# Two-layer transformer trunk with gated mixing, retention and gated feed-forward

A Trainium2 kernel in Tile, and a series of changes to it. Each change is traced through the code, then its result is given.

The kernel runs 288 token columns through a pooled mixing layer, a retention layer and two gated feed-forward blocks. Weights arrive as chunks of eight 128 by 128 blocks through three raw slots; ScalarE writes the F32R high part of each chunk, VectorE the remainder, and mm3 issues three matmuls per block into PSUM banks. product walks the output columns, and after every block tick advances generators on named sides, which interleave evacuation, norm statistics and the retention work of units with the matmul stream. Each retention head leaves four rhi and four rlo tiles in the eight-slot tags of hid1, and out_part multiplies them by ret_out. Tile orders engines by data dependences and gives slots out in the order of first writes.

## The inputs

The reference program's inputs, by name, type and shape:

~~~text
x_prompt: float32 [1, 256, 2048]
x_sample: float32 [8, 4, 2048]
state_pool: float32 [1, 8, 15, 1024]
state_ret: float32 [1, 8, 8, 256, 512]
state_conv: float32 [2, 8, 2, 5632]
w_mix_in: float32 [1, 2048, 3072]
w_pool_grp: float32 [1, 4, 256, 256]
pool_scale: float32 [1, 1024]
w_spatial: float32 [1, 4, 128, 128]
b_spatial: float32 [1, 4, 128]
sgu_norm_g: float32 [1, 1024]
sgu_norm_b: float32 [1, 1024]
w_mix_out: float32 [1, 2048, 2048]
w_q: float32 [1, 2048, 2048]
w_k: float32 [1, 2048, 2048]
w_v: float32 [1, 2048, 4096]
w_g: float32 [1, 2048, 4096]
ret_norm_g: float32 [1, 8, 512]
w_ret_out: float32 [1, 4096, 2048]
norm_mix_pre: float32 [2, 2048]
norm_mix_post: float32 [2, 2048]
norm_ffn_pre: float32 [2, 2048]
norm_ffn_post: float32 [2, 2048]
w_ffn_gate: float32 [2, 2048, 5632]
w_ffn_up: float32 [2, 2048, 5632]
w_dconv: float32 [2, 3, 5632]
b_dconv: float32 [2, 5632]
w_ffn_down: float32 [2, 5632, 2048]
~~~

## The kernel

This version passes the check below. Parts that the changes do not touch are left out, as marked.

~~~python
from contextlib import ExitStack
import numpy as np
import concourse.bass as bass
import concourse.tile as tile
from concourse import mybir
from concourse._compat import with_exitstack
F32 = mybir.dt.float32
F32R = mybir.dt.float32r
AF = mybir.ActivationFunctionType
ALU = mybir.AluOpType
D = 2048
KT = D // 128
SEQ = 256
NB = 8
DS = 4
NS = NB * DS
T = SEQ + NS
PAST = 2048
DFF = 5632
FT = DFF // 128
GRP = 11
HEADS = 8
EPS = 1e-6
WINDOWS = (2, 4, 8, 16)
PB = 15
CH = 8
HEAD = 6
TAIL = ((0, 1, 1), (1, 1, 0), (2, 2, 1), (4, 1, 0), (5, 2, 1), (7, 1, 0), (8, 1, 0), (9, 2, 1), (11, 1, 0), (12, 1, 1), (13, 2, 0), (15, 1, 0))
VEC = {}
def _vec_layout():
    n = 0
    for name, cols in (
        ("pre_mix0", KT), ("post_mix0", KT), ("pre_ffn0", KT), ("post_ffn0", KT),
        ("pre_mix1", KT), ("post_mix1", KT), ("pre_ffn1", KT), ("post_ffn1", KT),
        ("pool_scale", 8), ("conv0", 3 * FT), ("conv1", 3 * FT), ("bconv0", FT), ("bconv1", FT),
        ("gn", 32),
    ):
        VEC[name] = n
        n += cols
    return n
NVEC = _vec_layout()
C_ID = 0
C_INV = 128
C_MEO = C_INV + 64
C_AB = C_MEO + 2
C_SGM = C_AB + 2
NCONST = C_SGM + 32
H_DM = 0
H_SM = 256
H_XI = 288
H_ZS = 320
H_ZP = 352
NHC = 354
def shape_constants():
# ... lines 55 to 60 left out
    pos = np.concatenate([np.arange(SEQ), np.tile(PAST + np.arange(DS), NB)]).astype(f)
    ang = (pos[None, :] * inv[:, None]).astype(f).astype(np.float64)
    rot = np.stack([np.cos(ang), np.sin(ang)]).astype(f)
    for gi, w in enumerate(WINDOWS):
        c[:, C_INV + 16 * gi:C_INV + 16 * gi + 16] = 1.0 / np.minimum(np.arange(16) + 1, w)
    r = np.arange(128)
    c[:, C_MEO:C_MEO + 2] = (r[:, None] // DS % 2 == np.arange(2)[None, :])
    c[:, C_AB] = r % 32 // 8 == 2
    c[:, C_AB + 1] = np.choose(r % 32 // 8, (1, 1, -1, 0))
    j = np.arange(32)
    c[:32, C_SGM:C_SGM + 32] = (j[:, None] // DS == j[None, :] // DS) & (j[None, :] >= j[:, None])
    lg = np.log1p(-np.exp2(-5.0 - np.arange(HEADS))).astype(f).astype(np.float64)
    hc = np.zeros((HEADS, 128, NHC), f)
    jj = np.arange(128)[:, None]
    ii = np.arange(256)[None, :]
    part = r[:, None] % 32 // 8
    jrow = (8 * (r // 32) + r % 8)[:, None]
    i32 = np.arange(32)[None, :]
    for h in range(HEADS):
        dd = ii - jj
        hc[h, :, H_DM:H_DM + 256] = np.where(dd >= 0, np.exp(lg[h] * np.maximum(dd, 0)), 0.0) / 16.0
        ds_ = i32 - jrow
        ok = (ds_ >= 0) & (i32 // DS == jrow // DS) & (part < 3)
        hc[h, :, H_SM:H_SM + 32] = np.where(ok, np.exp(lg[h] * np.maximum(ds_, 0)), 0.0) / 16.0
        hc[h, :, H_XI:H_XI + 32] = np.exp(lg[h] * (i32 % DS + 1.0))
        hc[h, :, H_ZS:H_ZS + 32] = np.exp(lg[h] * (DS - 1.0 - i32 % DS)) / 16.0
        for jt in range(2):
            hc[h, :, H_ZP + jt] = np.exp(lg[h] * (255.0 - (128 * jt + np.arange(128)))) / 16.0
    g4 = [float(f(np.exp(lg[h] * DS))) for h in range(HEADS)]
    return c, rot, hc, g4
@with_exitstack
def trunk(ctx: ExitStack, tc: tile.TileContext, i, o, g4, order):
    nc = tc.nc
    V, A, G, PE = nc.vector, nc.scalar, nc.gpsimd, nc.tensor
    const = ctx.enter_context(tc.tile_pool(name="const", bufs=1))
    act = ctx.enter_context(tc.tile_pool(name="act", bufs=1))
    wraw = ctx.enter_context(tc.tile_pool(name="wraw", bufs=3))
    wsp = ctx.enter_context(tc.tile_pool(name="wsp", bufs=4))
    tmp = ctx.enter_context(tc.tile_pool(name="tmp", bufs=3))
    psum = ctx.enter_context(tc.tile_pool(name="psum", bufs=8, space=bass.MemoryType.PSUM))
    NCHUNK = i["w"].shape[0]
    chunks, raws = {}, {}
    state = {"loaded": 0, "hi": 0, "lo": 0, "next": 0}
    def load_chunk():
        c = state["loaded"]
        raw = wraw.tile([128, CH * 128], F32, tag="raw", name=f"raw{c}")
        nc.sync.dma_start(out=raw, in_=i["w"][c])
        raws[c] = raw
        state["loaded"] += 1
    def hi_chunk():
        c = state["hi"]
        hi = wsp.tile([128, CH * 128], F32R, tag="hi", name=f"whi{c}")
        lo = wsp.tile([128, CH * 128], F32R, tag="lo", name=f"wlo{c}")
        for a, b in ((0, 512), (512, 1024)) if c == 0 else ((0, 1024),):
            A.copy(hi[:, a:b], raws[c][:, a:b])
        chunks[c] = (hi, lo)
        state["hi"] += 1
    def lo_chunk():
        c = state["lo"]
        hi, lo = chunks[c]
        raw = raws.pop(c)
        for a, b in ((0, 512), (512, 1024)) if c == 0 else ((0, 1024),):
            V.tensor_tensor(lo[:, a:b], raw[:, a:b], hi[:, a:b].bitcast(F32), op=ALU.subtract)
        state["lo"] += 1
    def prefetch(loads, his, los):
        while state["loaded"] < min(loads, NCHUNK):
            load_chunk()
        while state["hi"] < min(his, NCHUNK):
            hi_chunk()
        while state["lo"] < min(los, NCHUNK):
            lo_chunk()
    def block(mat, kt, nt):
        n = state["next"]
        state["next"] += 1
        order.append((mat, kt, nt))
        c, b = divmod(n, CH)
        if b == 0:
            chunks.pop(c - 1, None)
        prefetch(c + 1, c + 1, c + 1)
        if b == 1:
# ... lines 141 to 146 left out
    def side(name, gen):
        sides[name][0].append(gen)
        if name == "evac" and len(sides[name][0]) == 1 and sides[name][1] == 0:
            step(name)
    def step(name):
        q = sides[name]
        while q[0]:
            try:
                q[1] = next(q[0][0])
                return True
            except StopIteration:
                q[0].pop(0)
        q[1] = 0
        return False
    def tick():
        for name, q in sides.items():
            if q[1] > 0:
                q[1] -= 1
            elif q[0]:
                step(name)
    def drain(*names):
        for name in names:
            while step(name):
                pass
    def mm3(ps, mat, kt, nt, rhs, start, stop, defer=None):
        wh, wl = block(mat, kt, nt)
        xh, xl = rhs
        PE.matmul(ps, wh, xh, start=start, stop=False)
        if defer is None:
            PE.matmul(ps, wh, xl, start=False, stop=False)
        else:
            defer.append(lambda: PE.matmul(ps, wh, xl, start=False, stop=False))
        PE.matmul(ps, wl, xh, start=False, stop=stop)
        tick()
    def bank(name):
        return psum.tile([128, 512], F32, tag="ps", name=name)
    def product(nts, kts, rhs, evac, first=0, prep=None, begin=None):
        head = nts[:first]
        ps = [bank("acc_h")[:, 0:T] for _ in head]
        for kk, kt in enumerate(kts):
            if prep is not None:
                prep(kk)
            low = [] if kk == 0 else None
            for j, (m_, n) in enumerate(head):
                mm3(ps[j], m_, kt, n, rhs[kt], kk == 0, kk == len(kts) - 1, low)
            for f in low or ():
                f()
        gap = min(8, len(kts) // 2)
        for j in range(len(head)):
            side("evac", evacuate(evac, j, ps[j], gap))
        for j in range(len(head), len(nts)):
            m_, n = nts[j]
            p = bank("acc_n")[:, 0:T]
            if begin is not None:
                begin(j)
            for kk, kt in enumerate(kts):
                mm3(p, m_, kt, n, rhs[kt], kk == 0, kk == len(kts) - 1)
            side("evac", evacuate(evac, j, p, gap))
        drain("evac")
    def evacuate(evac, j, p, gap):
        evac(j, p)
        yield gap
    xbuf = act.tile([128, KT, T], F32, tag="x", name="xbuf")
    x = [xbuf[:, k, :] for k in range(KT)]
    hh = [act.tile([128, T], F32R, tag=f"hh{k}", name=f"hh{k}") for k in range(KT)]
    hl = [act.tile([128, T], F32R, tag=f"hl{k}", name=f"hl{k}") for k in range(KT)]
    hs = {k: (hh[k], hl[k]) for k in range(KT)}
    mbuf = act.tile([128, KT * T], F32, tag="m", name="mbuf")
    m = mbuf.rearrange("p (k t) -> p k t", t=T)
    ALLK = list(range(KT))
    vec = const.tile([128, NVEC], F32, tag="vec", name="vec")
    cst = const.tile([128, NCONST], F32, tag="cst", name="cst")
    xr = i["x"].rearrange("k p t -> p k t")
    A.dma_start(out=vec[:, 0:KT], in_=i["vec"][:, 0:KT])
    for k0, k1 in ((0, 1), (1, 2), (2, 4), (4, 8), (8, 12), (12, 16)):
        nc.sync.dma_start(out=xbuf[:, k0:k1, :], in_=xr[:, k0:k1, :])
        load_chunk()
    nc.sync.dma_start(out=cst, in_=i["cst"])
    nc.sync.dma_start(out=vec[:, KT:], in_=i["vec"][:, KT:])
    ident = cst[:, C_ID:C_ID + 128]
    ones = const.tile([128, 128], F32, tag="ones", name="ones")
    V.memset(ones, 1.0)
    mhalf = const.tile([128, 4], F32, tag="mhalf", name="mhalf")
    V.memset(mhalf, -0.5)
    first = const.tile([128, 4], F32, tag="first", name="first")
    A.activation(first, mhalf, AF.Square)
    wz = const.tile([128, 128], F32R, tag="wz", name="wz")
    V.memset(wz.bitcast(F32), 0.0)
    def keep_warm(n):
        w = bank("warm")
        zeros = bass.AP(tensor=wz.tensor, offset=wz.offset, ap=[list(wz.ap[0]), [0, 4], [1, 128]])
        for _ in range(n):
            PE.matmul(w, wz, zeros, start=True, stop=True)
    def col(name, k):
        c = VEC[name] + k
        return vec[:, c:c + 1]
    BUFS = {"t": 4, "t2": 2, "gl": 4, "sq": 1}
    def t288(name, tag="t"):
        return tmp.tile([128, T], F32, tag=tag, name=name, bufs=BUFS[tag])
    def rms_stat(parts, between=None):
        ps = bank("st_ps")
        zeros = wz.bitcast(F32)
        PE.matmul(ps[0:96, 0:6], zeros[:, 0:96], zeros[:, 0:6], start=True, stop=False)
        for n, sq in enumerate(parts):
            if n and between:
                between()
            for t in range(3):
                PE.matmul(ps[0:96, 2 * t:2 * t + 2], sq[:, 96 * t:96 * t + 96], ones[:, 0:2],
                          start=False, stop=n == len(parts) - 1 and t == 2)
        ms = tmp.tile([96, 3], F32, tag="ms", name="ms")
        V.tensor_scalar(ms, ps[0:96, 0:6].rearrange("p (t c) -> p t c", c=2)[:, :, 0], 1.0 / D, EPS, op0=ALU.mult, op1=ALU.add)
        rs = tmp.tile([96, 3], F32, tag="rs", name="rs")
        G.tensor_tensor(rs, ms, mhalf[0:96, 0:3], op=ALU.pow)
        return rs
    def rms_bcast(rs):
        pb = bank("rb_ps")
        for t in range(3):
            r = rs[:, t:t + 1]
            r = bass.AP(tensor=r.tensor, offset=r.offset, ap=[list(r.ap[0]), [0, 128]])
            PE.matmul(pb[:, 96 * t:96 * t + 96], r, ident[0:96, 0:96], start=True, stop=True)
        return pb[:, 0:T]
    def square_add(sq, src, k):
        if k == 0:
            A.activation(sq, src, AF.Square)
        else:
            s = t288("sqt", tag="t2")
            A.activation(s, src, AF.Square)
            G.tensor_tensor(sq, sq, s, op=ALU.add)
    def split_to(hi, lo, src):
        A.copy(hi, src)
        yield 2
        V.tensor_tensor(lo, src, hi.bitcast(F32), op=ALU.subtract)
    def rb_side(sq, box):
        rs = rms_stat([sq])
        yield 4
        pb = rms_bcast(rs)
        rb = tmp.tile([128, T], F32, tag="rb", name="rb", bufs=1)
        V.tensor_copy(rb, pb)
        box.append(rb)
    def entry(gain, update, ahead):
        sq = t288("sq2", tag="sq")
        box = []
        done = [0]
        def upto(n):
            while done[0] < min(n, KT + 2):
                k = done[0]
                if k < KT:
                    update(k)
                if 1 <= k <= KT:
                    A.activation(hh[k - 1], x[k - 1], AF.Copy, scale=col(gain, k - 1))
                    square_add(sq, x[k - 1], k - 1)
                if k >= 2:
                    V.scalar_tensor_tensor(hl[k - 2], x[k - 2], col(gain, k - 2), hh[k - 2].bitcast(F32),
                                           op0=ALU.mult, op1=ALU.subtract)
                done[0] += 1
                if done[0] == KT + 2:
                    side("fast", late(rb_side(sq, box)))
        def late(g):
            yield 5
            yield from g
        def prep(kk):
            upto(kk + 3 + ahead)
        return prep, box
    def post_stat(parts, fill=None):
        drain("late")
        rs = rms_stat(parts, fill[0] if fill else lambda: keep_warm(3))
        if fill:
            fill[1]()
        else:
            keep_warm(5)
        pb = rms_bcast(rs)
        keep_warm(7)
        return pb
    def post_update(pb):
        def update(k):
            t = t288("pn")
            V.tensor_tensor(t, m[:, k, :], pb, op=ALU.mult)
            (V if k < 2 or k % 2 else G).tensor_tensor(x[k], x[k], t, op=ALU.add)
        return update
    def add_out(first, parts=None, gain=None):
        def evac(j, ps):
            if parts is None:
                if first:
                    A.copy(m[:, j, :], ps)
                else:
                    V.tensor_tensor(m[:, j, :], m[:, j, :], ps, op=ALU.add)
                return
            if not first:
                V.tensor_tensor(m[:, j, :], m[:, j, :], ps, op=ALU.add)
                ps = m[:, j, :]
            side("late", squared(j, ps))
        def squared(j, ps):
            if j < KT - 1:
                yield 1
            if j == 0:
                parts.append(t288("sqm", tag="sq"))
                A.activation(parts[0], ps, AF.Square)
            elif j < KT - 1:
                square_add(parts[0], ps, j)
            else:
                s = t288("sqt", tag="t2")
                A.activation(s, ps, AF.Square)
                parts.append(s)
            A.activation(m[:, j, :], ps, AF.Copy, scale=col(gain, j))
        return evac
    def layer_norm_rstd(mv, n):
        ve = tmp.tile([128, 1], F32, tag="ve", name="ve")
        V.tensor_scalar(ve[0:n], mv[0:n, 1:2], EPS, None, op0=ALU.add)
        r = tmp.tile([128, 1], F32, tag="lr", name="lr")
        G.tensor_tensor(r[0:n], ve[0:n], mhalf[0:n, 0:1], op=ALU.pow)
        return r
    with ExitStack() as l0:
        p0 = l0.enter_context(tc.tile_pool(name="p0", bufs=1))
        hid = l0.enter_context(tc.tile_pool(name="hid0", bufs=16))
        prep, rbox = entry("pre_mix0", lambda k: prefetch(3, (k + 1) // 3, k // 3), 2)
        keep_warm(11)
        sgg = p0.tile([128, 1024], F32, tag="sgb", name="sgg")
        bsb = mbuf[:, 3 * 1024:3 * 1024 + 4 * T].rearrange("p (h t) -> p h t", t=T)
        wst = p0.tile([128, 4, 128], F32, tag="wst", name="wst")
        wsd = p0.tile([128, 4, 32], F32, tag="wsd", name="wsd")
        pst = p0.tile([128, 8, NB + 1, PB], F32, tag="pst", name="pst")
        EW = PB + SEQ + NB * (PB + DS)
        exts = [p0.tile([128, EW], F32, tag=f"ext{e}", name=f"ext{e}") for e in range(2)]
# ... lines 370 to 392 left out
            def later():
                yield 4
                pt = bank("vt_ps")
                for tt in range(2):
                    PE.transpose(pt[:, 128 * tt:128 * tt + 128], gv[:, 128 * tt:128 * tt + 128], ident)
                PE.transpose(pt[0:32, 256:384], gv[:, 256:288], ident)
                A.copy(vtok[:, 0:2, 128 * j:128 * j + 128], pt[:, 0:256].rearrange("p (t d) -> p t d", d=128))
                A.copy(vtok[0:32, 2, 128 * j:128 * j + 128], pt[0:32, 256:384])
                if j == 7:
                    side("slow", v_norm())
            side("fast", later())
        def v_norm():
            for t, n in ((0, 128), (1, 128), (2, 32)):
                mv = tmp.tile([128, 2], F32, tag="mv", name="mv")
                st = tmp.tile([128, 2, 6], F32, tag="bst", name="bst")
# ... lines 408 to 413 left out
                nm = tmp.tile([128, 1], F32, tag="nm", name="nm")
# ... lines 415 to 419 left out
            sgb = p0.tile([128, 1024], F32, tag="sgb", name="sgb")
# ... lines 421 to 429 left out
        def evac_a(j, ps):
# ... lines 431 to 440 left out
            while st_ < w:
                dst = p0.tile([128, EW], F32, tag="dbl", name="dbl", bufs=2)
# ... lines 443 to 449 left out
        def pooled(j, src, ex, exs):
# ... lines 451 to 458 left out
            e16 = tmp.tile([128, 16], F32, tag="e16", name="e16")
            V.tensor_tensor(e16, src[:, PB:PB + 16], cst[:, C_INV + 16 * gi:C_INV + 16 * gi + 16], op=ALU.mult)
            V.tensor_tensor(d[:, 0:16], e16, ex[:, PB:PB + 16], op=ALU.subtract)
            hi = hid.tile([128, T], F32R, tag="hi", name=f"dhi{j}")
            lo = hid.tile([128, T], F32R, tag="lo", name=f"dlo{j}")
# ... lines 464 to 467 left out
        def mix(j):
            yield 3
            h = j // 2
            while not mixed.get("v"):
                assert step("slow") or mixed.get("v")
            pm = bank("mix_ps")
            for cc in range(2):
                PE.matmul(pm[:, 128 * cc:128 * cc + 128], vtok[:, cc, 128 * j:128 * j + 128], wst[:, h, :], start=True, stop=True)
            PE.matmul(pm[:, SEQ:T], vtok[:, 2, 128 * j:128 * j + 128], wsd[:, h, :], start=True, stop=True)
            b = t288("bm")
            V.tensor_tensor(b, pm[:, 0:T], bsb[:, h, :], op=ALU.add)
            mixed[j] = b
        def evac_u(j, ps):
            t = t288("zt")
            V.tensor_tensor(t, ps, rbox[0], op=ALU.mult)
            u = t288("gu", tag="gl")
            A.activation(u, t, AF.Gelu_apprx_tanh)
            b = mixed.pop(j)
            hi = hid.tile([128, T], F32R, tag="hi", name=f"bhi{j}")
            lo = hid.tile([128, T], F32R, tag="lo", name=f"blo{j}")
            osp[8 + j] = (hi, lo)
            side("late", gated(u, b, hi, lo))
        def gated(u, b, hi, lo):
            yield 2
            V.tensor_tensor(u, u, b, op=ALU.mult)
            yield from split_to(hi, lo, u)
        def evac_mix(j, ps):
            (evac_v, evac_a, evac_u)[j // 8](j % 8, ps)
        def begin_mix(j):
            if j >= 16:
                side("fast", mix(j - 16))
        product([("mix_in", n) for n in list(range(16, 24)) + list(range(16))], ALLK, hs, evac_mix,
                first=HEAD - 1, prep=prep, begin=begin_mix)
        def evac_grp(j, ps):
            sc = col("pool_scale", j)
            hi = hid.tile([128, T], F32R, tag="hi", name=f"ahi{j}")
            lo = hid.tile([128, T], F32R, tag="lo", name=f"alo{j}")
            A.activation(hi, ps, AF.Copy, scale=sc)
            V.scalar_tensor_tensor(lo, ps, sc, hi.bitcast(F32), op0=ALU.mult, op1=ALU.subtract)
            osp[j] = (hi, lo)
# ... lines 508 to 516 left out
    def ffn(l, pb):
        with ExitStack() as s:
            pf = s.enter_context(tc.tile_pool(name=f"pf{l}", bufs=1))
            hid = s.enter_context(tc.tile_pool(name=f"hidf{l}", bufs=GRP + 3))
            prep, rbox = entry(f"pre_ffn{l}", post_update(pb), 2)
            cs = pf.tile([128, FT, NB, 2], F32, tag="cs", name="cs")
            co = pf.tile([128, FT, NB + 1, 2], F32, tag="co", name="co")
            EW = 2 + SEQ + NB * (2 + DS)
            W = EW - 2
            exts = [pf.tile([128, EW], F32, tag=f"ext{e}", name=f"fext{e}") for e in range(3)]
# ... lines 527 to 530 left out
            def evac_gate(f, ps):
# ... lines 532 to 540 left out
                c = pf.tile([128, W], F32, tag="cv", name="cv", bufs=3)
                def w(t):
                    return col(f"conv{l}", t * FT + f)
# ... lines 544 to 552 left out
            def evac_up(f, ps):
                t = t288("ut")
                V.tensor_tensor(t, ps, rbox[0], op=ALU.mult)
                hi = hid.tile([128, T], F32R, tag="hi", name=f"fhi{f}")
                lo = hid.tile([128, T], F32R, tag="lo", name=f"flo{f}")
                hsp[f] = (hi, lo)
                side("late", gated(t, gl.pop(f), hi, lo))
            def gated(t, g, hi, lo):
                yield 2
                V.tensor_tensor(t, t, g, op=ALU.mult)
                yield from split_to(hi, lo, t)
            def pairs(fs, first=0, prep=None):
                product([(f"{w}{l}", f) for f in fs for w in ("gate", "up")], ALLK, hs,
                        lambda j, ps: (evac_gate, evac_up)[j % 2](fs[j // 2], ps), first=first, prep=prep)
            NG = FT // GRP
            parts = []
            for g in range(NG):
# ... lines 570 to 576 left out
                drain("late")
                product([(f"down{l}", n) for n in ALLK], fs, hsp, add_out(g == 0, parts if g == NG - 1 else None, f"post_ffn{l}"),
                        first=4 if g == NG - 1 else 0)
            G.dma_start(out=o["conv"][l], in_=co)
            return post_stat(parts)
    pb = ffn(0, pb)
    with ExitStack() as l1:
        hid = l1.enter_context(tc.tile_pool(name="hid1", bufs=8))
        p1 = l1.enter_context(tc.tile_pool(name="p1", bufs=1))
        prep, rbox = entry("pre_mix1", post_update(pb), 2)
        cosr = p1.tile([128, T], F32, tag="cosr", name="cosr")
        sinr = p1.tile([128, T], F32, tag="sinr", name="sinr")
        nc.sync.dma_start(out=cosr, in_=i["rot"][0])
        nc.sync.dma_start(out=sinr, in_=i["rot"][1])
        qpads = []
        for e in range(2):
            qp = p1.tile([128, 2, 256], F32, tag=f"qpad{e}", name=f"qpad{e}")
            G.memset(qp, 0.0)
            qpads.append(qp)
        kst = p1.tile([128, 2, 128], F32R, tag="kst", name="kst")
        kd = p1.tile([128, 2, 128], F32, tag="kd", name="kd")
        vsts = [p1.tile([128, 128], F32R, tag=f"vst{e}", name=f"vst{e}") for e in range(4)]
        s2w = [p1.tile([128, 128], F32R, tag=f"s2w{e}", name=f"s2w{e}") for e in range(2)]
        for w in (kst, kd, *vsts, *s2w):
            G.memset(w.bitcast(F32), 0.0)
        def rows(w):
            if len(w.shape) == 3:
                return w.rearrange("p t (g q c) -> p t g q c", q=4, c=8)
            return w.rearrange("p (g q c) -> p g q c", q=4, c=8)
        def toks(w):
            if len(w.shape) == 3:
                return w.rearrange("p t (g c) -> p t g c", c=8)
            return w.rearrange("p (g c) -> p g c", c=8)
        osp = {}
        rot, tail = [], []
        def rope(dst, a, b):
            if not rot:
                V.tensor_tensor(cosr, cosr, rbox[0], op=ALU.mult)
                V.tensor_tensor(sinr, sinr, rbox[0], op=ALU.mult)
                rot.append(1)
            for n, (f1, f2, op) in enumerate(((cosr, sinr, ALU.subtract), (sinr, cosr, ALU.add))):
                t1, t2 = t288("ra"), t288("rc", tag="t2")
                V.tensor_tensor(t1, a, f1, op=ALU.mult)
                V.tensor_tensor(t2, b, f2, op=ALU.mult)
                V.tensor_tensor(dst[:, n, :], t1, t2, op=op)
        def do_q(h, R, a, b):
            hc = R["hc"]
            qk = R["qk"] = p1.tile([128, 4, T], F32, tag="qk", name="qk")
            q = R["q"] = qk[:, 0:2, :]
            rope(q, a, b)
            qp = qpads[h % 2]
            for dt in range(2):
                qd = qp[:, dt, :]
                qd = bass.AP(tensor=qd.tensor, offset=qd.offset, ap=[list(qd.ap[0]), [64, 4], [36, 2], [1, DS]])
                V.tensor_tensor(qd, q[:, dt, SEQ:T].rearrange("p (g e s) -> p g e s", e=2, s=DS),
                                hc[:, H_XI:H_XI + 32].rearrange("p (g e s) -> p g e s", e=2, s=DS), op=ALU.mult)
        def do_k(h, R, a, b):
            hc = R["hc"]
# ... lines 635 to 637 left out
            ksf = tmp.tile([128, 2, 32], F32, tag="ksf", name="ksf", bufs=1)
            for dt in range(2):
                V.tensor_tensor(ksf[:, dt, :], k[:, dt, SEQ:T], hc[:, H_ZS:H_ZS + 32], op=ALU.mult)
            for dt in range(2):
                A.copy(ks[:, dt, :, 0, :], toks(ksf)[:, dt])
                V.tensor_tensor(ks[:, dt, :, 2, :], toks(ksf)[:, dt], ks[:, dt, :, 0, :].bitcast(F32), op=ALU.subtract)
                A.copy(ks[:, dt, :, 1, :], toks(ksf)[:, dt])
                for part in range(3):
                    A.copy(rows(kd)[:, dt, :, part, :], toks(k[:, dt, SEQ:T]))
            def later():
# ... lines 648 to 652 left out
                kzh = p1.tile([128, 2, 256], F32R, tag="kzh", name="kzh")
                kzl = p1.tile([128, 2, 256], F32R, tag="kzl", name="kzl")
# ... lines 655 to 664 left out
                km = R["km"] = p1.tile([128, 2, 256], F32R, tag="km", name="km", bufs=2)
# ... lines 666 to 676 left out
                sc = p1.tile([128, 384], F32, tag="sc", name="sc")
                sch = p1.tile([128, 384], F32R, tag="sch", name="sch")
                scl = p1.tile([128, 384], F32R, tag="scl", name="scl")
# ... lines 680 to 682 left out
                s2 = tmp.tile([128, 32], F32, tag="s2", name="s2", bufs=1)
                s2h = tmp.tile([128, 32], F32R, tag="s2h", name="s2h", bufs=1)
# ... lines 685 to 691 left out
        def do_v(h, R, e, ps):
            if e == 0:
                R["vt"] = (p1.tile([128, 2, 512], F32R, tag="vth", name="vth"),
                           p1.tile([128, 2, 512], F32R, tag="qk", name="vtl"))
                R["vs"] = p1.tile([128, 512], F32R, tag="vstk", name="vstk", bufs=2)
# ... lines 697 to 702 left out
            def later():
# ... lines 704 to 709 left out
                pj = pv[:, 0:256].rearrange("p (j e) -> p j e", e=128)
                A.copy(vh, pj)
                V.tensor_tensor(vl, pj, vh.bitcast(F32), op=ALU.subtract)
                A.copy(R["vs"][:, 128 * e:128 * e + 128], pv[:, 256:384])
                if e == 3:
                    side("slow", units(h, R))
# ... lines 716 to 718 left out
        def prompt_out(h, R):
            sc, vt, kz = R["sc"], R["vt"], R["kz"]
            while h and 4 * h - 1 not in osp:
                yield 1
            R["on"] = []
            def mm_split(ps, lhs, rhs, start, stop):
                (lh, ll), (rh, rl) = lhs, rhs
                PE.matmul(ps, lh, rh, start=start, stop=False)
                PE.matmul(ps, lh, rl, start=False, stop=False)
                PE.matmul(ps, ll, rh, start=False, stop=stop)
            v2 = [[w[:, jt, :] for w in vt] for jt in range(2)]
            for it in range(2):
                po = bank("av_ps")
                if it == 0:
                    mm_split(po, [w[:, 0:128] for w in sc], v2[0], True, True)
                else:
                    mm_split(po, [w[:, 128:256] for w in sc], v2[0], True, False)
                    mm_split(po, [w[:, 256:384] for w in sc], v2[1], False, True)
                R["on"].append(normed(po))
                yield 3
            def final_state(dt):
                pf = bank("sf_ps")
                for jt in range(2):
                    mm_split(pf, [w[:, jt, 128 * dt:128 * dt + 128] for w in kz], v2[jt], jt == 0, jt == 1)
                return pf
            last = []
            def put_state(dt, pf):
                if h < HEADS - 1:
                    sf = p1.tile([128, 512], F32, tag="sf", name="sf")
                else:
                    if not last:
                        last.append(p1.tile([128, 4, 512], F32, tag="s0", name="sfl"))
                    sf = last[0][:, dt, :]
                A.copy(sf, pf)
                G.dma_start(out=o["retp"][h, 128 * dt:128 * dt + 128, :], in_=sf)
            if h == HEADS - 1:
                tail.append((final_state, put_state))
                return
            for dt in range(2):
                put_state(dt, final_state(dt))
                yield 3
        retv = i["ret"].rearrange("(g e) h (t p) v -> e h t p g v", e=2, p=128)
        retsv = o["rets"].rearrange("(g e) h (t p) v -> e h t p g v", e=2, p=128)
        def load_state(h, e, dt):
            s0 = p1.tile([128, 4, 512], F32, tag="s0", name="s0")
            nc.sync.dma_start(out=s0, in_=retv[e, h, dt])
            return s0
        def units(h, R):
            qp, km, vs = qpads[h % 2], R["km"], R["vs"]
            pace = 16 if h < HEADS - 1 else 12
            pi = None
            for n in range(4):
                e, dt = n % 2, n // 2
                s0 = load_state(h, e, dt)
                yield 24
                if pi is None:
                    pi = bank("qi_ps")
                for g in range(4):
                    b = 2 * g + e
                    PE.matmul(pi[32 * g:32 * g + 32, :], qp[:, dt, 32 * b:32 * b + 32], s0[:, g, :],
                              start=n == 0, stop=False, tile_position=(0, 32 * g))
                if n == 3:
                    PE.matmul(pi, s2w[h % 2], vs, start=False, stop=True)
                pns = [bank("sn_ps") for _ in range(4)]
                for g in range(4):
                    PE.matmul(pns[g], km[32 * g:32 * g + 32, e, 128 * dt:128 * dt + 128], vs[32 * g:32 * g + 32, :],
                              start=True, stop=True, tile_position=(32 * g, 0))
                for g in range(4):
                    V.scalar_tensor_tensor(s0[:, g, :], s0[:, g, :], g4[h], pns[g], op0=ALU.mult, op1=ALU.add)
                    if g == 1:
                        yield 1
                G.dma_start(out=retsv[e, h, dt], in_=s0)
                if n == 3:
                    R["on"].append(normed(pi))
                yield pace
            on = R["on"]
            for e in range(4):
                pt = bank("ot_ps")
                for t in range(3):
                    PE.transpose(pt[:, 128 * t:128 * t + 128], on[t][:, 128 * e:128 * e + 128], ident)
                t = t288("og")
                V.scalar_tensor_tensor(t[:, 0:SEQ], pt[:, 0:SEQ], col("gn", 4 * h + e), R["g"][e][:, 0:SEQ],
                                       op0=ALU.mult, op1=ALU.mult)
                V.scalar_tensor_tensor(toks(t[:, SEQ:T]), pt[:, 256:384].rearrange("p (g c) -> p g c", c=32)[:, :, 0:8],
                                       col("gn", 4 * h + e), toks(R["g"][e][:, SEQ:T]), op0=ALU.mult, op1=ALU.mult)
                hi = hid.tile([128, T], F32R, tag="hi", name="rhi")
                lo = hid.tile([128, T], F32R, tag="lo", name="rlo")
                yield from split_to(hi, lo, t)
                osp[4 * h + e] = (hi, lo)
        def normed(po):
            st = tmp.tile([128, 6], F32, tag="bst", name="bst1")
            V.bn_stats(st, po)
            mv = tmp.tile([128, 2], F32, tag="mv", name="mv1")
            V.bn_aggr(mv, st)
            r = layer_norm_rstd(mv, 128)
            on = p1.tile([128, 512], F32, tag="on", name="on", bufs=3)
            V.tensor_scalar(on, po, mv[:, 0:1], r[:, 0:1], op0=ALU.subtract, op1=ALU.mult)
            return on
        def head(h):
            R = {"g": []}
            hc = R["hc"] = p1.tile([128, NHC], F32, tag="hc", name="hc")
            nc.sync.dma_start(out=hc, in_=i["hc"][h])
            nts = [("wq", 2 * h), ("wq", 2 * h + 1), ("wk", 2 * h), ("wk", 2 * h + 1)] \
                + [("wv", 4 * h + e) for e in range(4)]
            keep = []
            def evac(j, ps):
                if j in (0, 2):
                    keep.append(ps)
                elif j == 1:
                    do_q(h, R, keep.pop(), ps)
                elif j == 3:
                    do_k(h, R, keep.pop(), ps)
                else:
                    do_v(h, R, j - 4, ps)
            product(nts, ALLK, hs, evac, first=HEAD if h == 0 else 0, prep=prep if h == 0 else None)
            return R
        def gates(h, R):
            def evac(j, ps):
                while h and 4 * h - 1 not in osp:
                    assert step("slow") or 4 * h - 1 in osp
                t = t288("gt")
                V.tensor_tensor(t, ps, rbox[0], op=ALU.mult)
                g = t288("sg", tag="gl")
                A.activation(g, t, AF.Silu)
                R["g"].append(g)
            product([("wg", 4 * h + e) for e in range(4)], ALLK, hs, evac)
        def out_part(heads, parts):
            ks = [4 * h + e for h in heads for e in range(4)]
            while ks[-1] not in osp:
                assert step("slow") or ks[-1] in osp
            product([("ret_out", n) for n in ALLK], ks, osp, add_out(heads[0] == 0, parts, "post_mix1"),
                    first=4 if parts is not None else 0)
        parts = []
        for h in range(HEADS):
            R = head(h)
            if h == HEADS - 1:
                out_part([h - 2], None)
            gates(h, R)
            if h in (2, 4):
                out_part([h - 2, h - 1], None)
            elif h == HEADS - 2:
                out_part([h - 2], None)
        out_part([6], None)
        drain("fast")
        out_part([7], parts)
        drain("fast", "late", "slow")
        (final_state, put_state), pfs = tail[0], []
        pb = post_stat(parts, [lambda dt=dt: pfs.append(final_state(dt)) for dt in range(2)])
        for dt in range(2):
            put_state(dt, pfs[dt])
    pb = ffn(1, pb)
    yr = o["y"].rearrange("k p t -> p k t")
    for n in range(len(TAIL) + 1):
        if n < len(TAIL):
            k, w, eng = TAIL[n]
            mk = m[:, k:k + w, :]
            pbw = bass.AP(tensor=pb.tensor, offset=pb.offset, ap=[list(pb.ap[0]), [0, w], [1, T]])
            V.tensor_tensor(mk, mk, pbw, op=ALU.mult)
        if n:
            k, w, eng = TAIL[n - 1]
            xk = xbuf[:, k:k + w, :]
            (G if eng else V).tensor_tensor(xk, xk, m[:, k:k + w, :], op=ALU.add)
            (nc.sync if n % 2 else A).dma_start(out=yr[:, k:k + w, :], in_=xk)
    assert state["next"] == NCHUNK * CH, (state["next"], NCHUNK * CH)
NBLK = 6912 + 16
def weight_stream(order, mats):
    w = np.empty((NBLK // CH, 128, CH * 128), np.float32)
    for n, (mat, kt, nt) in enumerate(order):
        c, b = divmod(n, CH)
        w[c, :, b * 128:(b + 1) * 128] = mats[mat][kt * 128:(kt + 1) * 128, nt * 128:(nt + 1) * 128]
    return w
def kernel(**inputs):
# ... lines 891 to 895 left out
    def cols(v):
        return v.reshape(-1, 128).T
# ... lines 898 to 904 left out
    host = {
# ... lines 906 to 911 left out
        "bs": np.broadcast_to(np.concatenate([bs, bs, np.tile(bs[:, :DS], (1, NB))], axis=1)[None], (128, 4, T)),
        "ws": ws.transpose(2, 0, 1),
        "wsd": np.tile(ws[:, :DS, :DS].transpose(2, 0, 1), (NB, 1, NB)),
# ... lines 915 to 935 left out
    ins = {n: nc.dram_tensor(f"in_{n}_dram", s, dt, kind="ExternalInput").ap() for n, s in shapes.items()}
    out = {n: nc.dram_tensor(f"out_{n}_dram", s, dt, kind="ExternalOutput").ap() for n, s in outs.items()}
# ... lines 938 to 956 left out
~~~

## The check

Each version is built for the chip and then run in the instruction-level simulator with its race detector on. The run must end, and the outputs must be finite and agree with the reference within bounds. A version can fail by a data race (a PSUM bank conflict among them), a semaphore race, a deadlock, NaN or inf, wrong values, a read of memory that it has not written, or a refusal by the build. The simulator fills memory that was never written with NaN and refuses most reads of bytes that still belong to an earlier tile. Tile gives a tile its slot at its first write; tiles of one tag take their slots in the order in which the code first writes them, while other ready work may be reordered; a deadlock over slots is found when the kernel is built.

## Change 1, to the kernel above

This one passes the check and is taken as given; some later changes start from it.

~~~diff
--- before.py
+++ after.py
@@ -248,7 +248,7 @@
         zeros = wz.bitcast(F32)
         PE.matmul(ps[0:96, 0:6], zeros[:, 0:96], zeros[:, 0:6], start=True, stop=False)
         for n, sq in enumerate(parts):
-            if n and between:
+            if between and n == len(parts) - 1:
                 between()
             for t in range(3):
                 PE.matmul(ps[0:96, 2 * t:2 * t + 2], sq[:, 96 * t:96 * t + 96], ones[:, 0:2],
@@ -309,7 +309,7 @@
         return prep, box
     def post_stat(parts, fill=None):
         drain("late")
-        rs = rms_stat(parts, fill[0] if fill else lambda: keep_warm(3))
+        rs = rms_stat(parts, fill[0] if fill else None)
         if fill:
             fill[1]()
         else:
@@ -341,10 +341,10 @@
             if j == 0:
                 parts.append(t288("sqm", tag="sq"))
                 A.activation(parts[0], ps, AF.Square)
-            elif j < KT - 1:
+            elif j < KT - 3:
                 square_add(parts[0], ps, j)
             else:
-                s = t288("sqt", tag="t2")
+                s = t288("sqs", tag="gl")
                 A.activation(s, ps, AF.Square)
                 parts.append(s)
             A.activation(m[:, j, :], ps, AF.Copy, scale=col(gain, j))
@@ -608,7 +608,7 @@
                 return w.rearrange("p t (g c) -> p t g c", c=8)
             return w.rearrange("p (g c) -> p g c", c=8)
         osp = {}
-        rot, tail = [], []
+        rot, tail, projected = [], [], set()
         def rope(dst, a, b):
             if not rot:
                 V.tensor_tensor(cosr, cosr, rbox[0], op=ALU.mult)
@@ -741,14 +741,11 @@
                 for jt in range(2):
                     mm_split(pf, [w[:, jt, 128 * dt:128 * dt + 128] for w in kz], v2[jt], jt == 0, jt == 1)
                 return pf
-            last = []
             def put_state(dt, pf):
                 if h < HEADS - 1:
                     sf = p1.tile([128, 512], F32, tag="sf", name="sf")
                 else:
-                    if not last:
-                        last.append(p1.tile([128, 4, 512], F32, tag="s0", name="sfl"))
-                    sf = last[0][:, dt, :]
+                    sf = p1.tile([128, 512], F32, tag=f"s{dt}", name="sfl")
                 A.copy(sf, pf)
                 G.dma_start(out=o["retp"][h, 128 * dt:128 * dt + 128, :], in_=sf)
             if h == HEADS - 1:
@@ -760,22 +757,23 @@
         retv = i["ret"].rearrange("(g e) h (t p) v -> e h t p g v", e=2, p=128)
         retsv = o["rets"].rearrange("(g e) h (t p) v -> e h t p g v", e=2, p=128)
         def load_state(h, e, dt):
-            s0 = p1.tile([128, 4, 512], F32, tag="s0", name="s0")
-            nc.sync.dma_start(out=s0, in_=retv[e, h, dt])
+            s0 = []
+            for g in range(4):
+                s0.append(p1.tile([128, 512], F32, tag=f"s{g}", name=f"s{g}"))
+                nc.sync.dma_start(out=s0[g], in_=retv[e, h, dt, :, g, :])
             return s0
         def units(h, R):
             qp, km, vs = qpads[h % 2], R["km"], R["vs"]
-            pace = 16 if h < HEADS - 1 else 12
             pi = None
             for n in range(4):
                 e, dt = n % 2, n // 2
                 s0 = load_state(h, e, dt)
-                yield 24
+                yield (36 if h in (2, 4) else 25) if n else 20
                 if pi is None:
                     pi = bank("qi_ps")
                 for g in range(4):
                     b = 2 * g + e
-                    PE.matmul(pi[32 * g:32 * g + 32, :], qp[:, dt, 32 * b:32 * b + 32], s0[:, g, :],
+                    PE.matmul(pi[32 * g:32 * g + 32, :], qp[:, dt, 32 * b:32 * b + 32], s0[g],
                               start=n == 0, stop=False, tile_position=(0, 32 * g))
                 if n == 3:
                     PE.matmul(pi, s2w[h % 2], vs, start=False, stop=True)
@@ -784,13 +782,13 @@
                     PE.matmul(pns[g], km[32 * g:32 * g + 32, e, 128 * dt:128 * dt + 128], vs[32 * g:32 * g + 32, :],
                               start=True, stop=True, tile_position=(32 * g, 0))
                 for g in range(4):
-                    V.scalar_tensor_tensor(s0[:, g, :], s0[:, g, :], g4[h], pns[g], op0=ALU.mult, op1=ALU.add)
+                    V.scalar_tensor_tensor(s0[g], s0[g], g4[h], pns[g], op0=ALU.mult, op1=ALU.add)
+                    G.dma_start(out=retsv[e, h, dt, :, g, :], in_=s0[g])
                     if g == 1:
                         yield 1
-                G.dma_start(out=retsv[e, h, dt], in_=s0)
                 if n == 3:
                     R["on"].append(normed(pi))
-                yield pace
+                yield 10
             on = R["on"]
             for e in range(4):
                 pt = bank("ot_ps")
~~~

## Change 2, on top of change 1

~~~diff
--- before.py
+++ after.py
@@ -341,10 +341,10 @@
             if j == 0:
                 parts.append(t288("sqm", tag="sq"))
                 A.activation(parts[0], ps, AF.Square)
-            elif j < KT - 3:
+            elif j < KT - 1:
                 square_add(parts[0], ps, j)
             else:
-                s = t288("sqs", tag="gl")
+                s = t288("sqt", tag="t2")
                 A.activation(s, ps, AF.Square)
                 parts.append(s)
             A.activation(m[:, j, :], ps, AF.Copy, scale=col(gain, j))
@@ -608,7 +608,7 @@
                 return w.rearrange("p t (g c) -> p t g c", c=8)
             return w.rearrange("p (g c) -> p g c", c=8)
         osp = {}
-        rot, tail, projected = [], [], set()
+        rot, tail = [], []
         def rope(dst, a, b):
             if not rot:
                 V.tensor_tensor(cosr, cosr, rbox[0], op=ALU.mult)
~~~

The change adds all but the last of add_out's squares into parts[0] again, puts the last in a t2 tile, and removes the name projected. Two things are to be checked: whether the last sqt can hold its t2 slot until rms_stat reads it, and whether rms_stat, given two parts, sums all sixteen squares and calls between exactly once.

squared runs from the late side, which steps its generators in queue order, so the squares come in order j = 0 to 15. For j = 1 to 14, square_add writes an sqt tile of tag t2, and `G.tensor_tensor(sq, sq, s, op=ALU.add)` reads it on the next line. At j = 15 the last sqt takes one of the two t2 slots and enters parts. post_stat calls `drain("late")` and then rms_stat; the next t2 tiles belong to the next entry, after the matmuls that read parts. The slot depends on nothing later.

parts[0] holds fifteen squares and parts[1] the sixteenth. rms_stat reads three 96-column slices of each, all 288 columns, and sets stop only at n = 1, t = 2. `if between and n == len(parts) - 1:` is true once in the call that is given fill, so fill[0] and fill[1] leave two entries in pfs for two put_state calls. final_state accumulates in its own bank, and a clearing start reaches only that bank (the Trainium skill, PSUM — Partial Sum Buffer). Nothing read projected.

Verdict: it passes the check.

Result: the version passed the check.

## Change 3, on top of change 2

~~~diff
--- before.py
+++ after.py
@@ -768,7 +768,7 @@
             for n in range(4):
                 e, dt = n % 2, n // 2
                 s0 = load_state(h, e, dt)
-                yield (36 if h in (2, 4) else 25) if n else 20
+                yield 25 if n else 20
                 if pi is None:
                     pi = bank("qi_ps")
                 for g in range(4):
~~~

The change shortens the yield after load_state in units from 36 to 25 for heads 2 and 4, for every n but the first. Two things are to be checked: whether heads 2 and 4 write rhi and rlo only where out_part's last reads of those hid slots do not depend on that write, and whether pi and the four pns get ps banks beside the accumulators of product.

A side that yields v is stepped v + 1 ticks later, and each block ticks once. units now takes 34 ticks for n = 0 and 39 for each later n, so its first rhi copy, `A.copy(hi, src)`, comes 151 ticks after it starts. For head 2 the last later of do_v queues it after head(2), so it starts early in gates(2), here taken as the first column. From head(2)'s end, gates(2) has 64 ticks and out_part([0, 1]) 128, so the copy falls in columns 10 to 12 of 0 to 15.

hid1 has eight hi slots. Heads 0 and 1 hold four each, and every ret_out column reads all eight, column 15 last. Column 15 needs weights from a later `V.tensor_tensor(lo[:, a:b], raw[:, a:b], hi[:, a:b].bitcast(F32), op=ALU.subtract)`. The trunk is traced inside `tc.manual_schedule()`, which keeps VectorE's instructions in the order written, so that subtract stands behind rlo's, which waits for rhi. Three raw tiles not yet fully converted stop the weight loads.

The ps banks hold: pi, four pns and two accumulators make seven of eight.

Verdict: it deadlocks.

Result: the version deadlocked.

~~~text
DeadlockException: Deadlock detected!
Tile rhi_16371 (needed by I-16373, InstTensorCopy from kernel.py::276) is waiting for a slot of tag 'hi' of pool 'hid1' (bufs=8); all of that tag's slots are held by rhi_14456, rhi_14473, rhi_14484, rhi_14495, rhi_15371, rhi_15396, rhi_15423, rhi_15444.
Tile raw436_16356 (needed by I-16357, InstDMACopy from kernel.py::107) is waiting for a slot of tag 'raw' of pool 'wraw' (bufs=3); all of that tag's slots are held by raw433_16229, raw434_16261, raw435_16324.
If the tiles on a line above must be live at the same time, raise bufs= for their tag or give some of them another tag.
  line 937, in kernel: with tile.TileContext(nc) as tc:
~~~

## Change 4, on top of change 1

~~~diff
--- before.py
+++ after.py
@@ -768,7 +768,7 @@
             for n in range(4):
                 e, dt = n % 2, n // 2
                 s0 = load_state(h, e, dt)
-                yield (36 if h in (2, 4) else 25) if n else 20
+                yield 25 if n else 20
                 if pi is None:
                     pi = bank("qi_ps")
                 for g in range(4):
~~~

The change gives heads 2 and 4 the same 25-tick yield after load_state as the other heads, in place of 36, for n above 0. Two things are to be checked: whether the ps banks for pi and pns can be taken at the new points in product, and whether out_part has issued its last reads of the hid slots before units reuses them for rhi and rlo.

psum has eight banks. pi keeps one from n = 0 until normed at n = 3, each n takes four for pns, and product has one filling and one in evacuation: seven. Two ticks after the pns matmuls, the last `V.scalar_tensor_tensor(s0[g], s0[g], g4[h], pns[g], op0=ALU.mult, op1=ALU.add)` that reads them is issued. The groups now come 39 ticks apart, so the banks suffice.

The output loop is reached 34 + 3 × 39 = 151 ticks after units starts. Head 2's units is queued after head(2) and starts early in gates(2), here taken as its first column; gates(2) has 64 blocks, and out_part([0, 1]) adds 16 columns of 8. Its first rhi copy is therefore issued in columns 10 to 12, before column 15 has read osp.

All eight hi slots belong to heads 0 and 1 until column 15. The rhi copy waits on ScalarE for one. Column 15's weights need a later lo_chunk subtract, which in the written order that `tc.manual_schedule()` keeps on VectorE cannot pass the rlo subtract that waits for rhi. The three raw slots stay full, no weight load proceeds, and no slot is released.

Verdict: it deadlocks.

Result: the version deadlocked.

~~~text
DeadlockException: Deadlock detected!
Tile rhi_16379 (needed by I-16381, InstTensorCopy from kernel.py::276) is waiting for a slot of tag 'hi' of pool 'hid1' (bufs=8); all of that tag's slots are held by rhi_14464, rhi_14481, rhi_14492, rhi_14503, rhi_15379, rhi_15404, rhi_15431, rhi_15452.
Tile raw436_16364 (needed by I-16365, InstDMACopy from kernel.py::107) is waiting for a slot of tag 'raw' of pool 'wraw' (bufs=3); all of that tag's slots are held by raw433_16237, raw434_16269, raw435_16332.
If the tiles on a line above must be live at the same time, raise bufs= for their tag or give some of them another tag.
  line 937, in kernel: with tile.TileContext(nc) as tc:
~~~
